# A change to a kernel

A Trainium2 kernel in Tile. Each change is traced through the code before it is run; then its result is given, and at the end why.

## The inputs

From the reference program:

~~~python
D_MODEL = 2048
BATCH = 1
SEQ = 256
DEPTH = 2
CHUNK = 64
N_EVEN = (DEPTH + 1) // 2
N_ODD = DEPTH // 2
D_A = D_MODEL // 2
A_HEADS = 8
A_HEAD_DIM = D_A // A_HEADS
CONV_W = 4
LRU_C = 8.0
D_B = D_MODEL // 2
B_GROUPS = 8
B_GROUP_DIM = D_B // B_GROUPS
B_BLOCK = 128
C_HEADS = 8
C_HEAD_DIM = (D_MODEL // 2) // C_HEADS
D_C = C_HEADS * C_HEAD_DIM
SB_QBLOCK = 128
D_D = D_MODEL // 2
POOL_WINDOWS = (2, 4, 8, 16)
D_GROUPS = len(POOL_WINDOWS)
D_GROUP_DIM = D_D // D_GROUPS
D_FF = -(-8 * D_MODEL // (3 * 256)) * 256
ALPHA = (2 * DEPTH) ** 0.25
BETA = (8 * DEPTH) ** -0.25
EPS = 1e-5
kernel_name = "hybrid_rglru_gmlp_stickbreak_pool_deepnorm"
_first_inputs = setup_inputs
_narrow_inputs = setup_inputs
~~~

The reference program's inputs, by name, type and shape:

~~~text
x: float32 [1, 256, 2048]
c: float32 [1, 2048]
ada_w: float32 [2, 2048, 12288]
ada_b: float32 [2, 12288]
norm_g: float32 [2, 2, 2048]
norm_b: float32 [2, 2, 2048]
ffn_w_gate: float32 [2, 2048, 5632]
ffn_w_up: float32 [2, 2048, 5632]
ffn_w_down: float32 [2, 5632, 2048]
ab_w_in: float32 [1, 2048, 4096]
ab_conv_w: float32 [1, 4, 1024]
ab_conv_b: float32 [1, 1024]
ab_w_r: float32 [1, 8, 128, 128]
ab_b_r: float32 [1, 8, 128]
ab_w_i: float32 [1, 8, 128, 128]
ab_b_i: float32 [1, 8, 128]
ab_lambda: float32 [1, 1024]
ab_vnorm_g: float32 [1, 1024]
ab_vnorm_b: float32 [1, 1024]
ab_w_s: float32 [1, 8, 128, 128]
ab_b_s: float32 [1, 8, 128]
ab_w_out: float32 [1, 2048, 2048]
cd_w_in: float32 [1, 2048, 4096]
cd_w_pool: float32 [1, 4, 256, 256]
cd_pool_scale: float32 [1, 1024]
cd_w_out: float32 [1, 2048, 2048]
~~~

## The kernel

This version passes the check below.

~~~python
from contextlib import ExitStack, nullcontext
import concourse.bass as bass
import concourse.tile as tile
from concourse import bass_utils, mybir
from concourse._compat import with_exitstack
F32 = mybir.dt.float32
F32R = mybir.dt.float32r
AF = mybir.ActivationFunctionType
ALU = mybir.AluOpType
PSUM = bass.MemoryType.PSUM
P = 128
S = 256
D = 2048
KB = D // P
CH = 4
NB = 512
FF = 5632
NPAN = FF // NB
HEADS = 8
ALPHA = 4.0 ** 0.25
EPS = 1e-5
QSCALE = 128.0 ** -0.5
WINDOWS = (2, 4, 8, 16)
RATE_E = 1.0
RAW_GA = (0, 1)
RAW_OUT = (0, 1)
PAD = 16
FOLD = 2
BY_DMA = ('t3', 't4')
_VEC = {}
_off = 0
for _name, _n in (("ng", 48), ("nb", 48), ("cw", 32), ("cb", 8), ("br", 8), ("bi", 8),
                  ("lam", 8), ("bs", 8), ("psc", 8), ("icnt", 16), ("ab", 192)):
    _VEC[_name] = (_off, _off + _n)
    _off += _n
NVEC = _off
@with_exitstack
def trunk_kernel(ctx, tc, I, out):
    nc = tc.nc
    V, A, G, T = nc.vector, nc.scalar, nc.gpsimd, nc.tensor
    def pool(name, bufs, **kw):
        return ctx.enter_context(tc.tile_pool(name=name, bufs=bufs, **kw))
    const = pool("const", 1)
    p_raw = pool("raw", 4)
    p_h = pool("wh", 4)
    p_l = pool("wl", 4)
    p_xs = pool("xs", 4)
    p_res = pool("res", 1)
    p_row = pool("rows", 1)
    p_t = pool("tmp", 2)
    p_d = pool("dram", 2, space=bass.MemoryType.DRAM)
    silc = const.tile([P, D], F32, name="silc")
    nc.sync.dma_start(silc[0:1, :], I["c"])
    vec = const.tile([P, NVEC], F32, name="vec")
    nc.sync.dma_start(vec, I["vec"])
    ident = const.tile([P, P], F32, name="ident")
    negu = const.tile([P, P], F32, name="negu")
    ones = const.tile([P, P], F32, name="ones")
    G.memset(ones, 1.0)
    nones = const.tile([P, P], F32, name="nones")
    G.memset(nones, -1.0)
    mhalf = const.tile([P, 1], F32, name="mhalf")
    G.memset(mhalf, -0.5)
    half = const.tile([P, 1], F32, name="half")
    G.memset(half, 0.5)
    def vc(name, i, n=1):
        a = _VEC[name][0] + i
        return vec[:, a:a + n]
    mark = {"hold": None}
    def after_of(hold):
        return nullcontext() if hold is None else tc.issue_after(hold.ins)
    def split(src, hp, lp, shape, hname, lname):
        h = hp.tile(shape, F32R, name=hname)
        l = lp.tile(shape, F32R, name=lname)
        A.activation(h, src, AF.Copy)
        mark["v"] = V.tensor_tensor(l, src, h, op=ALU.subtract)
        return h, l
    mods = {}
    for l in range(2):
        for s in range(2):
            for nm in ("sc", "sh", "gt"):
                mods[l, s, nm] = const.tile([P, KB], F32, name=f"m{l}{s}{nm}")
    def ada_dot(acc, l, idx, kb):
        w = p_raw.tile([P, D], F32, name="w")
        nc.sync.dma_start(w, I["ada_w"][l, idx, kb])
        with after_of(mark["hold"]):
            for hf in range(2):
                cs = slice(hf * 1024, hf * 1024 + 1024)
                V.scalar_tensor_tensor(w[:, cs], w[:, cs], 1.0, silc[:, cs], op0=ALU.mult, op1=ALU.mult,
                                       accum_out=acc[:, hf:hf + 1])
    def ada_final(acc, l, s, nm, idx, k0, n):
        m = mods[l, s, nm][:, k0:k0 + n]
        V.tensor_tensor(m, acc[:, :, 0], acc[:, :, 1], op=ALU.add)
        bias = vc("ab", (6 * l + idx) * KB + k0, n)
        if nm == "sh":
            V.tensor_tensor(m, m, bias, op=ALU.add)
        else:
            V.scalar_tensor_tensor(m, m, 1.0, bias, op0=ALU.add, op1=ALU.add)
        ln = 2 * l + s - 1
        if nm == "sh" and ln >= 0:
            sc = mods[l, s, "sc"][:, k0:k0 + n]
            t4 = p_t.tile([P, n], F32, name="t4")
            V.tensor_tensor(t4, vc("nb", ln * 16 + k0, n), sc, op=ALU.mult)
            V.tensor_tensor(m, m, t4, op=ALU.add)
            V.tensor_tensor(sc, sc, vc("ng", ln * 16 + k0, n), op=ALU.mult)
    def ada_tiles(l, s, part, q, n=CH):
        for nm, idx in (("sc", 3 * s + 1), ("sh", 3 * s)) if part == "s" else (("gt", 3 * s + 2),):
            acc = p_t.tile([P, n, 2], F32, name="ga")
            for j in range(n):
                ada_dot(acc[:, j], l, idx, n * q + j)
                if j == n - 1:
                    ada_final(acc, l, s, nm, idx, n * q, n)
                yield
    def chain(units):
        for u in units:
            if callable(u):
                u()
            else:
                yield from ada_tiles(*u)
    def drain(gen, n=10 ** 6):
        for _ in range(n):
            if next(gen, 0) == 0:
                return
    def load_raw(src):
        w = p_raw.tile([P, 4, NB], F32, name="w")
        nc.sync.dma_start(w, src)
        return w
    def room_in(*names):
        def get(i):
            pl, name = names[i]
            return pl.tile([P, 2, NB], F32R, name=name)
        return get
    def load_spare(src, tiles):
        w = load_raw(src)
        out_ = []
        for hf in range(2):
            h, l = tiles[2 * hf:2 * hf + 2]
            ws = w[:, 2 * hf:2 * hf + 2]
            A.activation(h, ws, AF.Copy)
            mark["v"] = V.tensor_tensor(l, ws, h, op=ALU.subtract)
            out_.append((h, l))
        return out_
    def load_w(src, hold=None):
        w = load_raw(src)
        with after_of(hold):
            return [split(w[:, 2 * hf:2 * hf + 2], p_h, p_l, [P, 2, NB], "h", "l") for hf in range(2)]
    def products32(bk, x, w, tb, halves, first, last):
        ts = slice(tb * P, tb * P + P)
        for hf in halves:
            for k in (2 * hf, 2 * hf + 1):
                T.matmul(bk, x[:, k, ts], w[:, k], start=first and k == 0, stop=last and k == 3)
    def products(bk, st, hl, tb, halves, first, last):
        xh, xl = st
        ts = slice(tb * P, tb * P + P)
        for hf in halves:
            h, l = hl[hf]
            for j in range(2):
                k = 2 * hf + j
                T.matmul(bk, xh[:, k, ts], h[:, j], start=first and k == 0, stop=False)
                T.matmul(bk, xh[:, k, ts], l[:, j], start=False, stop=False)
                T.matmul(bk, xl[:, k, ts], h[:, j], start=False, stop=last and k == 3)
    psum = {}
    def spread(dst, n, bank, func):
        for i in range(n):
            cs = slice(i * NB, i * NB + NB)
            bk = bank(i)
            T.matmul(bk, ones[0:1, :], dst[0:1, cs], start=True, stop=True)
            A.activation(dst[:, cs], bk, func)
    def open_psum():
        psum["acc"] = pool("psacc", 6, space=PSUM)
        psum["aux"] = pool("psaux", 2, space=PSUM)
    def acc_bank():
        return psum["acc"].tile([P, NB], F32, name="acc")
    def linear(groups, chunks, wsrc, stat, evac, after=None, pump=None, opened=None, close=None,
               raw=None, hold=None, spare=None):
        ng, nch = len(groups), len(chunks)
        total = ng * nch
        tail = 1 if spare is None else 2
        for gi, group in enumerate(groups):
            banks = opened if gi == 0 and opened is not None else {}
            for ci, ch in enumerate(chunks):
                first, last = ci == 0, ci == nch - 1
                left = total - gi * nch - ci
                if first and banks:
                    if last:
                        for tb in range(2):
                            for nb in group:
                                evac(nb, tb, banks[nb, tb])
                    continue
                if close is not None and left == tail + 1 and pump is not None:
                    drain(pump.gen)
                if close is not None and left == tail:
                    rest = chunks[ci:]
                    sts = [stat(gi, c) for c in rest]
                    hls = {nb: [load_spare(wsrc(nb, c), [spare(4 * n + i) for i in range(4)]) if m else load_w(wsrc(nb, c))
                                for m, c in enumerate(rest)] for n, nb in enumerate(group)}
                    def finish(nb, tb):
                        for i in range(tail):
                            products(banks[nb, tb], sts[i], hls[nb][i], tb, range(2), False, i == tail - 1)
                    close(group, finish, banks, evac, tail == 2)
                    break
                st = stat(gi, ch)
                for nb in group:
                    xr = raw(gi, ci, nb) if raw is not None else None
                    held = hold if total - left <= 1 else None
                    hl = load_w(wsrc(nb, ch), held) if xr is None else load_raw(wsrc(nb, ch))
                    flush(mark["v"])
                    for hf in range(2):
                        for tb in range(2):
                            if first and hf == 0:
                                banks[nb, tb] = acc_bank()
                            if xr is None:
                                products(banks[nb, tb], st, hl, tb, (hf,), first, last)
                            else:
                                products32(banks[nb, tb], xr, hl, tb, (hf,), first, last)
                    if last:
                        for tb in range(2):
                            evac(nb, tb, banks[nb, tb])
                    if pump is not None and not (close is not None and left <= tail + 1):
                        mark["hold"] = held
                        pump()
                        mark["hold"] = None
            if after is not None:
                after(gi)
    def xs_split(src):
        return split(src, p_xs, p_xs, [P, CH, S], "xh", "xl")
    def transposed(src, n):
        pt = psum["aux"].tile([P, n, P], F32, name="aux")
        for i in range(n):
            T.transpose(pt[:, i], src[:, i * P:(i + 1) * P], ident)
        return pt
    def rows(l, s):
        rg = p_row.tile([P, D], F32, name="rg")
        nc.sync.dma_start(rg, I["norm_g"][l, s:s + 1, :].partition_broadcast(P))
        rb = p_row.tile([P, D], F32, name="rb")
        nc.sync.dma_start(rb, I["norm_b"][l, s:s + 1, :].partition_broadcast(P))
        return rg, rb
    gates = {}
    def gate_rows(l, s):
        gb = p_row.tile([P, D], F32, name="gb")
        pt = psum["aux"].tile([KB, P], F32, name="aux")
        T.transpose(pt, mods[l, s, "gt"], ident)
        g16 = p_t.tile([KB, P], F32, name="g16")
        A.activation(g16, pt, AF.Copy)
        if l == 0 and s == 0:
            for c in range(4):
                pt = psum["aux"].tile([P, CH, P], F32, name="aux")
                for j in range(CH):
                    k = CH * c + j
                    T.matmul(pt[:, j], ident[0:KB, k:k + 1].to_broadcast([KB, P]), g16, start=True, stop=True)
                A.activation(gb[:, c * NB:c * NB + NB], pt, AF.Copy)
            gates[l, s] = gb
            return
        gd = p_d.tile([1, D], F32, name="gd")
        nc.sync.dma_start(gd.rearrange("o (k p) -> (o k) p", p=P), g16)
        nc.sync.dma_start(gb, gd.partition_broadcast(P))
        gates[l, s] = gb
    def make_resid(x, key, stats):
        def evac(nb, tb, bk, between=None, now=False):
            cs = slice(nb * NB, nb * NB + NB)
            e = p_t.tile([P, NB], F32, name="t512")
            V.tensor_tensor(e, bk, gates[key][:, cs], op=ALU.mult)
            if between is not None:
                between()
            def rest():
                V.scalar_tensor_tensor(x[:, tb, cs], x[:, tb, cs], ALPHA, e, op0=ALU.mult, op1=ALU.add)
                V.bn_stats(stats[tb][:, nb], x[:, tb, cs])
            if now:
                rest()
            else:
                later.append(rest)
        return evac
    later = []
    def flush(behind):
        if later:
            with tc.issue_after(behind.ins):
                for f in later:
                    f()
            later.clear()
    def norm_stats(stats):
        mv = p_t.tile([P, 2], F32, name="mv")
        V.bn_aggr(mv, stats)
        rs = p_t.tile([P, 1], F32, name="rs")
        V.tensor_scalar(rs, mv[:, 1:2], EPS, None, op0=ALU.add)
        G.tensor_tensor(rs, rs, mhalf, op=ALU.pow)
        return mv[:, 0:1], rs
    ENGINES = {nc.vector.engine, nc.scalar.engine, nc.tensor.engine}
    def normalize(l, s, x, stats, group2, src2, once, now=range(4)):
        nl, ns = (l, 1) if s == 0 else (1, 0)
        Gc, Bc = mods[nl, ns, "sc"], mods[nl, ns, "sh"]
        r = {"xs": []}
        def xn(tb, c):
            cs = slice(c * NB, c * NB + NB)
            return V.tensor_scalar(x[:, tb, cs], x[:, tb, cs], *r[tb], op0=ALU.subtract, op1=ALU.mult)
        def affine(hx, tb, c):
            pt = transposed(x[:, tb, c * NB:c * NB + NB], 4)
            for j in range(CH):
                k = 4 * c + j
                if j >= 4:
                    V.tensor_scalar(hx[:, j], pt[:, j], Gc[:, k:k + 1], Bc[:, k:k + 1], op0=ALU.mult, op1=ALU.add)
                else:
                    A.activation(hx[:, j], pt[:, j], AF.Identity, scale=Gc[:, k:k + 1], bias=Bc[:, k:k + 1])
        def halves(hx, tb, c):
            ts = slice(tb * P, tb * P + P)
            h, l_ = r["xs"][c]
            A.activation(h[:, :, ts], hx, AF.Copy)
            r["end"] = V.tensor_tensor(l_[:, :, ts], hx, h[:, :, ts], op=ALU.subtract)
        def chunk(tb, c):
            hx = p_t.tile([P, CH, P], F32, name="t512")
            affine(hx, tb, c)
            halves(hx, tb, c)
        def close(group, finish_, banks, evac, early):
            n0, n1 = group
            with tc.manual_schedule(engines=ENGINES):
                for nb, tb in ((n0, 0), (n1, 0), (n0, 1)) + (() if early else ((n1, 1),)):
                    finish_(nb, tb)
                evac(n0, 0, banks[n0, 0], now=True)
                evac(n1, 0, banks[n1, 0], now=True)
                r[0] = norm_stats(stats[0])
                if early:
                    xn(0, 0)
                    xn(0, 1)
                    evac(n0, 1, banks[n0, 1], now=True)
                else:
                    evac(n0, 1, banks[n0, 1], lambda: xn(0, 0), now=True)
                r["xs"] = [(p_xs.tile([P, CH, S], F32R, name="xh"), p_xs.tile([P, CH, S], F32R, name="xl"))
                           for _ in range(4)]
                ws = {nb: load_raw(src2(nb, 0)) for nb in group2}
                nb2 = r["banks"] = {}
                hx = p_t.tile([P, CH, S], F32, name="hx0", bufs=1)
                affine(hx[:, :, 0:P], 0, 0)
                if early:
                    finish_(n1, 1)
                evac(n1, 1, banks[n1, 1], now=True)
                r[1] = norm_stats(stats[1])
                r["hold"] = xn(1, 0)
                if not early:
                    xn(0, 1)
                xn(1, 1)
                for nb in group2:
                    nb2[nb, 0] = acc_bank()
                    products32(nb2[nb, 0], hx, ws[nb], 0, range(1), True, once)
                    if nb == group2[1]:
                        affine(hx[:, :, P:S], 1, 0)
                    products32(nb2[nb, 0], hx, ws[nb], 0, range(1, 2), True, once)
                if 1 in now:
                    chunk(0, 1)
                for nb in group2:
                    nb2[nb, 1] = acc_bank()
                    products32(nb2[nb, 1], hx, ws[nb], 1, range(2), True, once)
                    if 1 in now and nb == group2[0]:
                        chunk(1, 1)
                halves(hx[:, :, 0:P], 0, 0)
                halves(hx[:, :, P:S], 1, 0)
            for c in (2, 3):
                for tb in range(2):
                    with tc.issue_after(r["end"].ins):
                        xn(tb, c)
                    if c in now:
                        chunk(tb, c)
        r["close"], r["chunk"] = close, chunk
        return r
    def residual(x, rg, rb, part):
        tb = part // 2
        with tc.issue_after(mark["v"].ins):
            for c in (2 * (part % 2), 2 * (part % 2) + 1):
                cs = slice(c * NB, c * NB + NB)
                V.tensor_tensor(x[:, tb, cs], x[:, tb, cs], rg[:, cs], op=ALU.mult)
                V.tensor_tensor(x[:, tb, cs], x[:, tb, cs], rb[:, cs], op=ALU.add)
    def ffn_src(l):
        def src(nb, ch):
            pan, up = divmod(nb, 2)
            return (I["wu"] if up else I["wg"])[l, pan, ch]
        return src
    def product(bk, st, hl, first, last=False):
        xh, xl = st
        for hf in range(2):
            h, l = hl[hf]
            for j in range(2):
                k = 2 * hf + j
                T.matmul(bk, xh[:, k], h[:, j], start=first and k == 0, stop=False)
                T.matmul(bk, xh[:, k], l[:, j], start=False, stop=False)
                T.matmul(bk, xl[:, k], h[:, j], start=False, stop=last and k == 3)
    def put(st, v):
        A.activation(st[0], v, AF.Copy)
        V.tensor_tensor(st[1], v, st[0], op=ALU.subtract)
    def fold_tokens(pool_, xs, room):
        sx = [pool_.tile([P, 3, CH, P], F32R, name=n) for n in ("sxh", "sxl")]
        t0, t1 = slice(0, P), slice(P, S)
        def view(c, ts):
            return xs[c][0][:, :, ts], xs[c][1][:, :, ts]
        a21, a11, s, a = (room[i // 2][:, 2 * (i % 2):2 * (i % 2) + 2].rearrange("p a (c d) -> p (a c) d", d=P) for i in range(4))
        x11, x12, x22, s3 = view(0, t0), view(1, t0), view(1, t1), view(0, t1)
        s1, s2, s4 = ((sx[0][:, i], sx[1][:, i]) for i in range(3))
        V.tensor_tensor(a21, *s3, op=ALU.add)
        V.tensor_tensor(a11, *x11, op=ALU.add)
        V.tensor_tensor(a, *x22, op=ALU.add)
        V.tensor_tensor(s, a21, a, op=ALU.subtract)
        put(s1, s)
        V.tensor_tensor(s, s, a11, op=ALU.subtract)
        put(s2, s)
        V.tensor_tensor(a, *x12, op=ALU.add)
        V.tensor_tensor(a, a, s, op=ALU.add)
        put(s4, a)
        V.tensor_tensor(a21, a11, a21, op=ALU.subtract)
        return x11, x12, x22, s1, s2, s3, s4, a21
    def folded(src, pans, xs, tokens, emit):
        x11, x12, x22, s1, s2, s3, s4, a21 = tokens
        put(s3, a21)
        def halves_of(w):
            return [split(w[:, 2 * hf:2 * hf + 2], p_h, p_l, [P, 2, NB], "h", "l") for hf in range(2)]
        def plain(bks, w, c, first, last):
            hl = halves_of(w)
            for hf in range(2):
                for tb in range(2):
                    products(bks[tb], xs[c], hl, tb, (hf,), first, last)
        def t512(name="t512"):
            return p_t.tile([P, NB], F32, name=name)
        def transient():
            return psum["aux"].tile([P, NB], F32, name="aux")
        done = []
        def flush_panel():
            for f in done:
                f()
            done.clear()
        for pan in pans:
            g, u = 2 * pan, 2 * pan + 1
            b11 = load_raw(src(g, 0))
            b12 = p_row.tile([P, 4, NB], F32, name="rg")
            nc.sync.dma_start(b12, src(u, 0))
            m1 = transient()
            product(m1, x11, halves_of(b11), True, True)
            c11 = t512("sg0")
            A.activation(c11, m1, AF.Copy)
            be, bd = acc_bank(), acc_bank()
            V.tensor_tensor(b11, b11, b12, op=ALU.add)
            b22 = load_raw(src(u, 1))
            if "t3" in BY_DMA:
                G.dma_start(b12, src(u, 1), accum_op=ALU.add)
            plain((be, bd), load_raw(src(u, 2)), 2, True, False)
            flush_panel()
            m5 = transient()
            product(m5, s1, halves_of(b11), True, True)
            t = p_row.tile([P, 4, NB], F32, name="rb")
            V.tensor_tensor(t, b11, b22, op=ALU.add)
            m6 = transient()
            product(m6, s2, halves_of(t), True, True)
            if "t4" in BY_DMA:
                G.dma_start(t, src(g, 1), accum_op=ALU.add)
            c21 = t512("sg1")
            V.tensor_tensor(c21, c11, m6, op=ALU.add)
            c12 = t512()
            V.tensor_tensor(c12, m5, c21, op=ALU.subtract)
            bb, ba = acc_bank(), acc_bank()
            plain((bb, ba), load_raw(src(g, 2)), 2, True, False)
            if "t3" not in BY_DMA:
                V.tensor_tensor(b12, b12, b22, op=ALU.add)
            product(be, s4, halves_of(b22), False)
            m7 = transient()
            product(m7, s3, halves_of(b12), True, True)
            V.tensor_tensor(c21, c21, m7, op=ALU.add)
            c22 = t512()
            V.tensor_tensor(c22, c12, m7, op=ALU.subtract)
            plain((be, bd), load_raw(src(u, 3)), 3, False, True)
            V.tensor_tensor(c12, c12, be, op=ALU.add)
            V.tensor_tensor(c22, c22, bd, op=ALU.add)
            b21 = load_raw(src(g, 1))
            product(bb, x12, halves_of(b21), False)
            if "t4" not in BY_DMA:
                V.tensor_tensor(t, t, b21, op=ALU.add)
            product(ba, x22, halves_of(t), False)
            plain((bb, ba), load_raw(src(g, 3)), 3, False, True)
            for tb, (sg, up, bk) in enumerate(((c11, c12, bb), (c21, c22, ba))):
                V.tensor_tensor(sg, sg, bk, op=ALU.add)
                A.activation(sg, sg, AF.Silu)
                V.tensor_tensor(sg, sg, up, op=ALU.mult)
                done.append(lambda pan=pan, tb=tb, sg=sg: emit(pan, tb, sg))
        flush_panel()
    def ffn(l, ln, resid, x, pump, passes, finish):
        xs = ln["xs"]
        with tc.tile_pool(name=f"hid{l}", bufs=1) as p_hid:
            hid = [p_hid.tile([P, CH, S], F32, name=f"hid{c}") for c in range(NPAN)]
            sil = {}
            def slot(pan):
                return pan if passes is None else (pan - 1) % NPAN
            def evac_gu(nb, tb, bk, part=None):
                pan, up = divmod(nb, 2)
                if not up:
                    sg = p_t.tile([P, NB], F32, name=f"sg{tb}")
                    if part is None:
                        A.activation(sg, bk, AF.Silu)
                    else:
                        V.tensor_tensor(sg, part, bk, op=ALU.add)
                        A.activation(sg, sg, AF.Silu)
                    sil[tb] = sg
                    return
                sg = sil[tb]
                if part is None:
                    V.tensor_tensor(sg, sg, bk, op=ALU.mult)
                else:
                    V.tensor_tensor(part, part, bk, op=ALU.add)
                    V.tensor_tensor(sg, sg, part, op=ALU.mult)
                emit(pan, tb, sg)
            def emit(pan, tb, sg):
                pt = transposed(sg, 4)
                nc.any.tensor_copy(hid[slot(pan)][:, :, tb * P:(tb + 1) * P], pt)
            src = ffn_src(l)
            p0 = 0
            if passes is not None:
                p0 = 5
                groups = [(2 * p, 2 * p + 1) for p in range(p0)]
                def part(nb, tb):
                    return hid[nb][:, 2 * tb:2 * tb + 2].rearrange("p a b -> p (a b)")
                def stash(nb, tb, bk):
                    A.activation(part(nb, tb), bk, AF.Copy)
                def add(nb, tb, bk):
                    V.tensor_tensor(part(nb, tb), part(nb, tb), bk, op=ALU.add)
                def final(nb, tb, bk):
                    evac_gu(nb, tb, bk, part(nb, tb))
                for ch in range(4):
                    linear(groups, (ch,), src, lambda gi, c: xs[c], (stash, add, add, final)[ch],
                           pump=passes[ch] if ch < 3 else pump, opened=ln["banks"] if ch == 0 else None, hold=ln["hold"] if ch == 0 else None)
                    if ch < 3:
                        drain_all(passes[ch])
            p1 = FOLD if l else NPAN
            parts = {gi: range(4 * gi // min(4, p1 - p0), 4 * (gi + 1) // min(4, p1 - p0)) for gi in range(min(4, p1 - p0))}
            def after(gi):
                for part in parts.get(gi, ()):
                    resid(part)
                if l and gi == 0:
                    tokens.extend(fold_tokens(p_hid, xs, hid[9:11]))
            tokens = []
            linear([(2 * p, 2 * p + 1) for p in range(p0, p1)], range(4), src, lambda gi, ch: xs[ch], evac_gu,
                   after=after, pump=pump if l == 0 else None, opened=ln["banks"] if p0 == 0 else None,
                   hold=ln["hold"] if p0 == 0 else None)
            if p1 < NPAN:
                folded(src, range(p1, NPAN), xs, tokens, emit)
            rg, rb = rows(l, 1)
            if l == 0:
                gate_rows(l, 1)
            else:
                pump = Hook(pump, {18: lambda: gate_rows(l, 1)})
            stats = [p_t.tile([P, 4, 6], F32, name=f"st{tb}") for tb in range(2)]
            res, close = finish(stats, rg, rb)
            linear([(0, 1), (2, 3)], range(NPAN), lambda nb, ch: I["wd"][l, nb, ch],
                   lambda gi, ch: xs_split(hid[slot(ch)]), make_resid(x, (l, 1), stats),
                   pump=pump, close=close, spare=room_in(*((p_hid, f"hid{i}") for i in range(8))))
        return res
    def out_proj(l, y, x, w, pump, room, now=range(4)):
        late_rows = []
        if l:
            gate_rows(l, 0)
        stats = [p_t.tile([P, 4, 6], F32, name=f"st{tb}") for tb in range(2)]
        ys = {}
        def stat(gi, ch):
            if ch not in ys:
                ys[ch] = xs_split(y[ch])
            return ys[ch]
        nxt = ffn_src(l)
        ln = normalize(l, 0, x, stats, (0, 1), nxt, l == 0, now)
        linear([(0, 1), (2, 3)], (2, 3, 0, 1), lambda nb, ch: w[nb, ch], stat, make_resid(x, (l, 0), stats), pump=pump,
               close=ln["close"], spare=room_in(*room) if room else None,
               raw=lambda gi, ci, nb: y[(2, 3, 0, 1)[ci]] if l == 0 and gi == 0 and 2 * ci + nb in RAW_OUT else None)
        def resid(part):
            if part == 0:
                late_rows.extend(rows(l, 0))
            residual(x, *late_rows, part)
        return ln, resid
    def lru_rate():
        n = HEADS
        lam = vc("lam", 0, n)
        w = const.tile([P, 7, n], F32, name="lru")
        ab, gs, s1, s2, pl, rate, decay = (w[:, i] for i in range(7))
        V.scalar_tensor_tensor(ab, lam, -1.0, lam, op0=ALU.mult, op1=ALU.max)
        A.activation(gs, ab, AF.Sigmoid, scale=-1.0)
        V.tensor_scalar(s1, gs, -1.0, 2.0, op0=ALU.mult, op1=ALU.add)
        V.reciprocal(s1, s1)
        V.tensor_tensor(s1, s1, gs, op=ALU.mult)
        V.tensor_tensor(s2, s1, s1, op=ALU.mult)
        V.tensor_scalar(pl, s2, 1.0 / 17, None, op0=ALU.mult)
        for k in (15, 13, 11, 9, 7, 5, 3):
            V.scalar_tensor_tensor(pl, pl, 1.0 / k, s2, op0=ALU.add, op1=ALU.mult)
        V.scalar_tensor_tensor(pl, pl, 1.0, s1, op0=ALU.add, op1=ALU.mult)
        V.tensor_scalar(ab, lam, -1.0, 0.0, op0=ALU.mult, op1=ALU.max)
        V.tensor_scalar(pl, pl, 8.0, None, op0=ALU.mult)
        V.scalar_tensor_tensor(rate, ab, 4.0, pl, op0=ALU.mult, op1=ALU.add)
        V.tensor_scalar(decay, rate, -2.0, None, op0=ALU.mult)
        return rate, decay
    def mixer_ab(pump):
        with ExitStack() as st:
            p1 = st.enter_context(tc.tile_pool(name="ab1", bufs=1))
            y = [p1.tile([P, CH, S], F32, name=f"y{c}") for c in range(4)]
            scr = p_res.tile([P, 2, D], F32, name="x")
            vg = scr[:, 0].rearrange("p (a b) -> p a b", a=2)
            wri = scr[:, 1].rearrange("p (g h e) -> p g h e", g=2, h=HEADS)
            wst = p1.tile([P, HEADS, P], F32, name="wst")
            rg = p_row.tile([P, 1024], F32, name="rg")
            rb = p_row.tile([P, 1024], F32, name="rb")
            ug = p1.tile([P, 2, 1024], F32, name="ug")
            vst = [p_t.tile([P, 2, 6], F32, name=f"vs{tb}") for tb in range(2)]
            xat, xs = {}, []
            src = lambda nb, ch: I["w_ab"][nb, ch]
            xa_sb = [y[j].rearrange("p (t a) b -> p t (a b)", t=2) for j in range(2)]
            dst = {7: vg[:, :, NB:], 4: ug[:, :, 0:NB], 5: ug[:, :, NB:]}
            with tc.tile_pool(name="pshead", bufs=1, space=PSUM) as p8, tc.tile_pool(name="hraw", bufs=3) as p_hr:
                head = [(nb, tb) for nb in (0, 1, 6) for tb in range(2)]
                banks = {k: p8.tile([P, NB], F32, name=f"hd{k[0]}{k[1]}") for k in head}
                def stream(nb, ch):
                    hl = load_w(src(nb, ch))
                    for tb in range(2):
                        bk = p8.tile([P, NB], F32, name=f"hs{tb}")
                        products(bk, xs[ch], hl, tb, range(2), True, True)
                        d = dst[nb][:, tb]
                        if ch == 0:
                            A.activation(d, bk, AF.Copy)
                        else:
                            V.tensor_tensor(d, d, bk, op=ALU.add)
                        if ch == 3:
                            A.activation(d, d, AF.Gelu_apprx_tanh)
                spread(silc, 4, lambda i: p8.tile([P, NB], F32, name=f"hs{i % 2}"), AF.Silu)
                for kb in range(KB):
                    ch, k = divmod(kb, CH)
                    xt = y[ch]
                    ada = ada_tiles(0, 0, "s", kb, 1)
                    if kb == 0:
                        drain(ada)
                    if kb == 4:
                        rate = lru_rate()
                    if k == 0:
                        nc.sync.dma_start(xt, I["xT"][:, 4 * ch:4 * ch + 4])
                    w = p_hr.tile([P, 3, NB], F32, name="w")
                    nc.sync.dma_start(w, I["w_hd"][kb])
                    drain(ada)
                    sc, sh = (mods[0, 0, n][:, kb:kb + 1] for n in ("sc", "sh"))
                    V.tensor_scalar(xt[:, k], xt[:, k], sc, sh, op0=ALU.mult, op1=ALU.add)
                    for i, (nb, tb) in enumerate(head):
                        T.matmul(banks[nb, tb], xt[:, k, tb * P:tb * P + P], w[:, i // 2], start=kb == 0, stop=kb == KB - 1)
                    if k == 3:
                        xs.append(xs_split(xt))
                    elif ch > 0:
                        stream((7, 4, 5)[k], ch - 1)
                nc.sync.dma_start(ident, I["ident"])
                nc.sync.dma_start(negu, I["negu"])
                nc.sync.dma_start(rg[0:1, :], I["vn_g"])
                nc.sync.dma_start(rb[0:1, :], I["vn_b"])
                for row in (rg, rb):
                    spread(row, 2, lambda i: p8.tile([P, NB], F32, name=f"hs{i % 2}"), AF.Copy)
                for nb, tb in head:
                    if nb < 2:
                        A.activation(xa_sb[nb][:, tb], banks[nb, tb], AF.Copy)
                    else:
                        A.activation(vg[:, tb, 0:NB], banks[nb, tb], AF.Gelu_apprx_tanh)
                for nb in (7, 4, 5):
                    stream(nb, 3)
                    pump()
                nc.sync.dma_start(wri[:, 0], I["w_r"])
                nc.sync.dma_start(wri[:, 1], I["w_i"])
                nc.sync.dma_start(wst, I["w_s"])
                G.memset(wst[64:P, :, 0:64], 0.0)
            open_psum()
            p2 = st.enter_context(tc.tile_pool(name="ab2", bufs=1))
            def rg_lru(j):
                xa = xat[j]
                xc = p2.tile([P, CH, S], F32, name="xc")
                for i in range(CH):
                    h = 4 * j + i
                    A.activation(xc[:, i], xa[:, i, 0:S], AF.Identity, scale=vc("cw", h), bias=vc("cb", h))
                    for k in range(1, 4):
                        V.scalar_tensor_tensor(xc[:, i], xa[:, i, k:k + S], vc("cw", 8 * k + h), xc[:, i],
                                               op0=ALU.mult, op1=ALU.add)
                rt = p2.tile([P, CH, S], F32, name="rt")
                ii = p2.tile([P, CH, S], F32, name="ii")
                ra = p2.tile([P, CH, S], F32, name="ra")
                for i in range(CH):
                    h = 4 * j + i
                    pr = psum["aux"].tile([P, 2, S], F32, name="aux")
                    for g in range(2):
                        T.matmul(pr[:, g], wri[:, g, h], xc[:, i], start=True, stop=True)
                    A.activation(rt[:, i], pr[:, 0], AF.Sigmoid, bias=vc("br", h))
                    end = A.activation(ii[:, i], pr[:, 1], AF.Sigmoid, bias=vc("bi", h))
                with tc.issue_after(end.ins):
                    for i in range(CH):
                        h = 4 * j + i
                        A.activation(ra[:, i], rt[:, i], AF.Exp, scale=rate[1][:, h:h + 1])
                        A.activation(rt[:, i], rt[:, i], AF.Tanh, scale=rate[0][:, h:h + 1])
                V.tensor_tensor(ii, ii, xc, op=ALU.mult)
                A.activation(rt, rt, AF.Sqrt)
                V.scalar_tensor_tensor(rt, ra, 1.0, rt, op0=ALU.add, op1=ALU.mult)
                V.tensor_tensor(ii, ii, rt, op=ALU.mult)
                for i in range(CH):
                    V.tensor_tensor_scan(y[j][:, i], ra[:, i], ii[:, i], 0.0, op0=ALU.mult, op1=ALU.add)
            def evac(nb, tb, bk):
                j = nb - 2
                ts = slice(tb * P, tb * P + P)
                e = p_t.tile([P, NB], F32, name="t512")
                A.activation(e, bk, AF.Gelu_apprx_tanh)
                pt = transposed(e, 4)
                V.tensor_tensor(y[j][:, :, ts], y[j][:, :, ts], pt, op=ALU.mult)
            def spatial(j):
                for tb in range(2):
                    pt = psum["aux"].tile([P, CH, P], F32, name="aux")
                    for i in range(CH):
                        g = 4 * j + i
                        T.matmul(pt[:, i], wst[:, g], vg[:, tb, g * P:(g + 1) * P], start=True, stop=True)
                    e = p_t.tile([P, CH, P], F32, name="t512")
                    for i in range(CH):
                        g = 4 * j + i
                        V.scalar_tensor_tensor(e[:, i], pt[:, i], vc("bs", g), ug[:, tb, g * P:(g + 1) * P],
                                               op0=ALU.add, op1=ALU.mult)
                    pt = transposed(e.rearrange("p a b -> p (a b)"), 4)
                    A.activation(y[2 + j][:, :, tb * P:(tb + 1) * P], pt, AF.Copy)
            def conv_in(j):
                xat[j] = p2.tile([P, CH, 3 + S], F32, name=f"xat{j}")
                G.memset(xat[j][:, :, 0:3], 0.0)
                for tb in range(2):
                    pt = transposed(xa_sb[j][:, tb], 4)
                    A.activation(xat[j][:, :, 3 + tb * P:3 + tb * P + P], pt, AF.Copy)
            def v_norm():
                for tb in range(2):
                    for j in range(2):
                        V.bn_stats(vst[tb][:, j], vg[:, tb, j * NB:(j + 1) * NB])
                    mean, rs = norm_stats(vst[tb])
                    V.scalar_tensor_tensor(vg[:, tb], vg[:, tb], mean, rg, op0=ALU.subtract, op1=ALU.mult)
                    V.scalar_tensor_tensor(vg[:, tb], vg[:, tb], rs, rb, op0=ALU.mult, op1=ALU.add)
            todo = {1: lambda: (conv_in(0), conv_in(1)), 2: lambda: rg_lru(0), 4: v_norm,
                    5: lambda: (spatial(0), spatial(1)), 6: lambda: rg_lru(1)}
            count = [0]
            def pump2():
                count[0] += 1
                pump()
                if count[0] in todo:
                    todo[count[0]]()
            linear([(2, 3)], (2, 3, 0, 1), src, lambda gi, ch: xs[ch], evac, pump=pump2,
                   raw=lambda gi, ci, nb: y[2 + ci] if ci < 2 and 2 * ci + nb - 2 in RAW_GA else None)
            x = p_res.tile([P, 2, D], F32, name="x")
            nc.sync.dma_start(x, I["x"])
            return x, out_proj(0, y, x, I["w_ab_out"], pump, (), (0,))
    def mixer_cd(ln, x, resid, pump):
        xs = ln["xs"]
        with tc.tile_pool(name="cd1", bufs=1) as p1, tc.tile_pool(name="cd2", bufs=2) as p2:
            y = [p1.tile([P, CH, S], F32, name=f"y{c}") for c in range(4)]
            qt, kt, vt, late = {}, {}, {}, []
            rows_ = {}
            def load_pool():
                wp = p_row.tile([P, 4, 2, S], F32, name="rg")
                nc.sync.dma_start(wp, I["w_pool"])
                rows_["wp"] = wp
                rows_["v"] = p_row.tile([P, 2, 2, NB], F32, name="rb")
            pt_ = {}
            def pooling(j):
                px = pt_[j]
                for i in range(2):
                    g = 2 * j + i
                    w = WINDOWS[g]
                    src = px[:, 2 * i:2 * i + 2]
                    cur = src
                    sh = 1
                    while sh < w:
                        nx = p2.tile([P, 2, PAD + S], F32, name="win")
                        V.tensor_tensor(nx[:, :, 2 * sh - 1:], cur[:, :, 2 * sh - 1:],
                                        cur[:, :, sh - 1:PAD + S - sh], op=ALU.add)
                        cur = nx
                        sh *= 2
                    pp = p2.tile([P, 2, S], F32, name="pp")
                    V.scalar_tensor_tensor(pp, cur[:, :, PAD:], 1.0 / w, src[:, :, PAD:], op0=ALU.mult, op1=ALU.subtract)
                    n = w - 1
                    for k in range(2):
                        V.tensor_tensor(pp[:, k, 0:n], cur[:, k, PAD:PAD + n], vc("icnt", 0, n), op=ALU.mult)
                    V.tensor_tensor(pp[:, :, 0:n], pp[:, :, 0:n], src[:, :, PAD:PAD + n], op=ALU.subtract)
                    pr = psum["aux"].tile([P, 2, S], F32, name="aux")
                    for e in range(2):
                        for k in range(2):
                            T.matmul(pr[:, e], rows_["wp"][:, g, k, e * P:(e + 1) * P], pp[:, k], start=k == 0, stop=k == 1)
                    for e in range(2):
                        A.activation(y[2 + j][:, 2 * i + e], pr[:, e], AF.Copy, scale=vc("psc", 2 * g + e))
            def attention(j, hs):
                Q, K, VT = qt[j], kt[j], vt[j]
                zs, bs = [], []
                for i in hs:
                    pz = psum["aux"].tile([P, 384], F32, name="aux")
                    T.matmul(pz[:, 0:S], K[:, i, 0:P], Q[:, i], start=True, stop=True)
                    T.matmul(pz[:, S:384], K[:, i, P:S], Q[:, i, P:S], start=True, stop=True)
                    z = p2.tile([P, 384], F32, name="z")
                    A.activation(z, pz, AF.Copy)
                    th = p2.tile([P, 384], F32, name="th")
                    A.activation(th, z, AF.Tanh, scale=0.5)
                    V.scalar_tensor_tensor(th, th, -1.0, th, op0=ALU.mult, op1=ALU.max)
                    zs.append(z)
                    bs.append(th)
                for n, i in enumerate(hs):
                    z, sp = zs[n], bs[n]
                    A.activation(sp, sp, AF.Ln, scale=0.5, bias=half)
                    V.scalar_tensor_tensor(sp, z, 0.0, sp, op0=ALU.max, op1=ALU.subtract)
                    mask(sp)
                    pz = psum["aux"].tile([P, 384], F32, name="aux")
                    T.matmul(pz[:, 0:P], negu, sp[:, 0:P], start=True, stop=True)
                    T.matmul(pz[:, P:S], negu, sp[:, P:S], start=True, stop=False)
                    T.matmul(pz[:, P:S], nones, sp[:, S:384], start=False, stop=True)
                    T.matmul(pz[:, S:384], negu, sp[:, S:384], start=True, stop=True)
                    V.tensor_tensor(z, z, pz, op=ALU.add)
                for n, i in enumerate(hs):
                    w = zs[n]
                    A.activation(w, w, AF.Exp)
                    mask(w)
                    o = psum["aux"].tile([P, S], F32, name="aux")
                    T.matmul(o[:, 0:P], VT[:, 0, i * P:(i + 1) * P], w[:, 0:P], start=True, stop=True)
                    T.matmul(o[:, P:S], VT[:, 0, i * P:(i + 1) * P], w[:, P:S], start=True, stop=False)
                    T.matmul(o[:, P:S], VT[:, 1, i * P:(i + 1) * P], w[:, S:384], start=False, stop=True)
                    A.activation(y[j][:, i], o, AF.Copy)
            def mask(t):
                for c in (0, S):
                    G.affine_select(t[:, c:c + P], t[:, c:c + P], pattern=[[1, P]], compare_op=ALU.is_gt, fill=0.0,
                                    base=0, channel_multiplier=-1)
            def evac(nb, tb, bk):
                kind, j = divmod(nb, 2)
                ts = slice(tb * P, tb * P + P)
                if kind == 2:
                    if tb == 0:
                        vt[j] = rows_["v"][:, j]
                    A.activation(vt[j][:, tb], bk, AF.Copy)
                    if tb == 1:
                        late.append(("a", j))
                    return
                e = p_t.tile([P, NB], F32, name="t512")
                if kind == 0:
                    A.activation(e, bk, AF.Copy, scale=QSCALE)
                else:
                    A.activation(e, bk, AF.Copy)
                pt = transposed(e, 4)
                if kind == 3:
                    if tb == 0:
                        pt_[j] = p1.tile([P, CH, PAD + S], F32, name=f"pt{j}")
                        G.memset(pt_[j][:, :, 0:PAD], 0.0)
                    V.tensor_copy(pt_[j][:, :, PAD + tb * P:PAD + tb * P + P], pt)
                    if tb == 1:
                        late.append(("p", j))
                else:
                    dst, nm = (qt, "q") if kind == 0 else (kt, "k")
                    if tb == 0:
                        dst[j] = p1.tile([P, CH, S], F32, name=f"{nm}t{j}")
                    V.tensor_copy(dst[j][:, :, ts], pt)
            def after(gi):
                n = count[0]
                if gi == 0:
                    load_pool()
                    todo.update({n + 2: lambda: pooling(0), n + 5: lambda: pooling(1), **{n + 7 + i: (lambda i=i: resid(i)) for i in range(4)}})
                elif gi == 1:
                    todo.update({n + 1: lambda: attention(0, (0, 1)), n + 4: lambda: attention(0, (2, 3))})
                else:
                    attention(1, (0, 1))
                    attention(1, (2, 3))
            todo, count = {}, [0]
            def pump2():
                count[0] += 1
                pump()
                if count[0] in todo:
                    todo[count[0]]()
            linear([(6, 7), (0, 2, 4), (1, 3, 5)], range(4), lambda nb, ch: I["w_cd"][nb, ch],
                   lambda gi, ch: xs[ch], evac, after=after, pump=pump2, opened=ln["banks"], hold=ln["hold"])
            return out_proj(1, y, x, I["w_cd_out"], pump, [(p1, n) for n in ("y0", "y1", "y2", "y3", "qt0", "qt1", "kt0", "kt1")])
    class Hook:
        def __init__(self, pump, todo):
            self.gen, self.pump, self.todo, self.count = pump.gen, pump, todo, 0
        def __call__(self):
            self.count += 1
            self.pump()
            if self.count in self.todo:
                self.todo[self.count]()
    class Pump:
        def __init__(self, units, rate):
            self.gen, self.rate, self.owed = chain(units), rate, 0.0
        def __call__(self):
            self.owed += self.rate
            while self.owed >= 1:
                drain(self.gen, 1)
                self.owed -= 1
    def drain_all(p):
        drain(p.gen)
    G1, G2, S2 = ([(0, "g", q) for q in range(4)], [(1, "g", q) for q in range(4)], [(1, "s", q) for q in range(4)])
    S1 = [(0, "s", q) for q in range(4)]
    def units(l, *lists):
        return [(l,) + u for li in lists for u in li]
    early = Pump(units(0, G1) + [lambda: gate_rows(0, 0)] + units(0, S2[:1]), RATE_E)
    rest = Pump(units(0, G2) + units(1, S1, G1), 0.65)
    late = Pump(units(1, S2), 0.84)
    last = Pump(units(1, G2), 1.0)
    x, (ln, resid) = mixer_ab(early)
    drain_all(early)
    def next_chunk(q):
        return Pump(units(0, S2[q:q + 1]) + [lambda: (ln["chunk"](0, q), ln["chunk"](1, q))], 1.0)
    mid = [next_chunk(q) for q in (1, 2, 3)]
    def finish0(stats, rg, rb):
        n = normalize(0, 1, x, stats, (6, 7), lambda nb, ch: I["w_cd"][nb, ch], False)
        return (n, lambda part: residual(x, rg, rb, part)), n["close"]
    ln1, resid = ffn(0, ln, resid, x, rest, mid, finish0)
    drain_all(rest)
    ln2, resid = mixer_cd(ln1, x, resid, late)
    drain_all(late)
    def finish1(stats, rg, rb):
        def tail(tb):
            mean, rs = norm_stats(stats[tb])
            cols = [slice(c * NB, c * NB + NB) for c in range(4)]
            for c, cs in enumerate(cols):
                V.scalar_tensor_tensor(x[:, tb, cs], x[:, tb, cs], mean, rg[:, cs], op0=ALU.subtract, op1=ALU.mult)
                if c:
                    finish(tb, rs, cols[c - 1])
            finish(tb, rs, cols[3])
        def finish(tb, rs, cs):
            V.scalar_tensor_tensor(x[:, tb, cs], x[:, tb, cs], rs, rb[:, cs], op0=ALU.mult, op1=ALU.add)
            nc.sync.dma_start(out[tb * P:(tb + 1) * P, cs], x[:, tb, cs])
        def close(group, finish_, banks, evac, early):
            n0, n1 = group
            with tc.manual_schedule(engines=ENGINES):
                for tb in range(2):
                    for nb in group:
                        finish_(nb, tb)
                evac(n0, 0, banks[n0, 0], now=True)
                evac(n1, 0, banks[n1, 0], now=True)
                tail(0)
                evac(n0, 1, banks[n0, 1], now=True)
                evac(n1, 1, banks[n1, 1], now=True)
                tail(1)
        return None, close
    ffn(1, ln2, resid, x, last, None, finish1)
    drain_all(last)
def _layout(i):
    import numpy as np
    f = {k: np.asarray(v) for k, v in i.items()}
    def wt(w):
        k, n = w.shape
        return w.reshape(k // 512, 4, P, n // NB, NB).transpose(3, 0, 2, 1, 4)
    def cols(v):
        return v.reshape(-1, P).T
    r = {"c": f["c"]}
    r["ada_w"] = f["ada_w"].transpose(0, 2, 1).reshape(2, 6, KB, P, D)
    ng, nb_ = f["norm_g"].reshape(4, D)[:3], f["norm_b"].reshape(4, D)[:3]
    icnt = np.broadcast_to((np.float32(1.0) / np.arange(1, 17, dtype=np.float32))[None], (P, 16))
    r["vec"] = np.concatenate(
        [cols(ng), cols(nb_), cols(f["ab_conv_w"]), cols(f["ab_conv_b"]), cols(f["ab_b_r"]),
         cols(f["ab_b_i"]), cols(f["ab_lambda"]), cols(f["ab_b_s"]), cols(f["cd_pool_scale"]), icnt, cols(f["ada_b"])], axis=1)
    r["ident"] = np.eye(P, dtype=np.float32)
    r["negu"] = -np.tril(np.ones((P, P), np.float32))
    x = f["x"][0]
    r["x"] = x.reshape(2, P, D).transpose(1, 0, 2)
    r["xT"] = x.T.reshape(KB, P, S).transpose(1, 0, 2)
    r["norm_g"], r["norm_b"] = f["norm_g"], f["norm_b"]
    r["vn_g"], r["vn_b"] = f["ab_vnorm_g"], f["ab_vnorm_b"]
    r["w_r"] = f["ab_w_r"][0].transpose(1, 0, 2)
    r["w_i"] = f["ab_w_i"][0].transpose(1, 0, 2)
    r["w_s"] = f["ab_w_s"][0].transpose(2, 0, 1)
    r["w_pool"] = f["cd_w_pool"][0].reshape(4, 2, P, 256).transpose(2, 0, 1, 3)
    wi = f["ab_w_in"][0]
    r["w_hd"] = np.concatenate([wi[:, :1024], wi[:, 3072:3584]], axis=1).reshape(KB, P, 3, NB)
    r["w_ab"], r["w_ab_out"] = wt(f["ab_w_in"][0]), wt(f["ab_w_out"][0])
    r["w_cd"], r["w_cd_out"] = wt(f["cd_w_in"][0]), wt(f["cd_w_out"][0])
    for n, s in (("wg", "ffn_w_gate"), ("wu", "ffn_w_up"), ("wd", "ffn_w_down")):
        r[n] = np.stack([wt(f[s][0]), wt(f[s][1])])
    return {k: np.ascontiguousarray(v) for k, v in r.items()}
def kernel(**inputs):
    import concourse.bacc as bacc
    arrays = _layout(inputs)
    nc = bacc.Bacc("TRN2", target_bir_lowering=False, num_devices=1, dynamic_dma_scratch_size=1024)
    aps = {n: nc.dram_tensor(f"in_{n}", a.shape, mybir.dt.from_np(a.dtype), kind="ExternalInput").ap()
           for n, a in arrays.items()}
    out = nc.dram_tensor("out_y", (S, D), F32, kind="ExternalOutput").ap()
    with tile.TileContext(nc) as tc:
        trunk_kernel(tc, aps, out)
    r = bass_utils.run_bass_kernel_spmd(nc, [{f"in_{n}": a for n, a in arrays.items()}], core_ids=[0])
    return r.results[0]["out_y"].reshape(1, S, D)
~~~

## The check

Each version is built for the chip and then run in the instruction-level simulator with its race detector on. The run must end, and the outputs must be finite and agree with the reference within bounds. A version can fail by a data race, a semaphore race, a deadlock, NaN or inf, wrong values, a read of memory that it has not written, or a refusal by the build. The simulator fills memory that was never written with NaN and refuses most reads of bytes that still belong to an earlier tile. Tile gives a tile its slot at its first write; tiles of one tag take their slots in the order in which the code first writes them, while other ready work may be reordered; a deadlock over slots is found when the kernel is built. The race detector takes semaphore waits and drains, with what follows from them, as order. Queue order serves between TensorE's matmuls and transposes, except in the row-tile case below; on another engine it does not order a compute instruction's write after an earlier compute instruction's read, whatever the distance. It also counts as data races, when nothing orders them, two engines on one PSUM bank and 32-partition quadrant, reads included; two matmuls from different row tiles of one tiling mode into one bank and quadrant; and two Pool instructions in which different Q7 cores both read or both write the same 16 partitions, the cores being counted from each operand's start partition. A wait on an engine's compute instruction covers its earlier compute instructions. Most reads of SBUF or PSUM bytes last written under another tensor's name are refused, padding included.

## Change 1, to the kernel above

~~~diff
--- before.py
+++ after.py
@@ -288,7 +288,7 @@
     def normalize(l, s, x, stats, group2, src2, once, now=range(4)):
         nl, ns = (l, 1) if s == 0 else (1, 0)
         Gc, Bc = mods[nl, ns, "sc"], mods[nl, ns, "sh"]
-        r = {"xs": []}
+        r = {"xs": [], "hold": None}
         def xn(tb, c):
             cs = slice(c * NB, c * NB + NB)
             return V.tensor_scalar(x[:, tb, cs], x[:, tb, cs], *r[tb], op0=ALU.subtract, op1=ALU.mult)
@@ -331,13 +331,17 @@
                 affine(hx[:, :, 0:P], 0, 0)
                 if early:
                     finish_(n1, 1)
+                else:
+                    xn(0, 1)
+                    for nb in group2:
+                        nb2[nb, 0] = acc_bank()
+                        products32(nb2[nb, 0], hx, ws[nb], 0, range(2), True, once)
                 evac(n1, 1, banks[n1, 1], now=True)
                 r[1] = norm_stats(stats[1])
-                r["hold"] = xn(1, 0)
-                if not early:
-                    xn(0, 1)
-                xn(1, 1)
-                for nb in group2:
+                if early:
+                    r["hold"] = xn(1, 0)
+                    xn(1, 1)
+                for nb in group2 if early else ():
                     nb2[nb, 0] = acc_bank()
                     products32(nb2[nb, 0], hx, ws[nb], 0, range(1), True, once)
                     if nb == group2[1]:
@@ -345,6 +349,10 @@
                     products32(nb2[nb, 0], hx, ws[nb], 0, range(1, 2), True, once)
                 if 1 in now:
                     chunk(0, 1)
+                if not early:
+                    xn(1, 0)
+                    xn(1, 1)
+                    affine(hx[:, :, P:S], 1, 0)
                 for nb in group2:
                     nb2[nb, 1] = acc_bank()
                     products32(nb2[nb, 1], hx, ws[nb], 1, range(2), True, once)
@@ -740,6 +748,9 @@
         with tc.tile_pool(name="cd1", bufs=1) as p1, tc.tile_pool(name="cd2", bufs=2) as p2:
             y = [p1.tile([P, CH, S], F32, name=f"y{c}") for c in range(4)]
             qt, kt, vt, late = {}, {}, {}, []
+            upper = p1.tile([P, 2, P], F32, name="upper")
+            G.memset(upper, float("inf"))
+            G.affine_select(upper, upper, pattern=[[0, 2], [1, P]], compare_op=ALU.is_gt, fill=0.0, base=0, channel_multiplier=-1)
             rows_ = {}
             def load_pool():
                 wp = p_row.tile([P, 4, 2, S], F32, name="rg")
@@ -808,9 +819,8 @@
                     T.matmul(o[:, P:S], VT[:, 1, i * P:(i + 1) * P], w[:, S:384], start=False, stop=True)
                     A.activation(y[j][:, i], o, AF.Copy)
             def mask(t):
-                for c in (0, S):
-                    G.affine_select(t[:, c:c + P], t[:, c:c + P], pattern=[[1, P]], compare_op=ALU.is_gt, fill=0.0,
-                                    base=0, channel_multiplier=-1)
+                d = t.rearrange("p (a b) -> p a b", b=P)[:, 0:3:2]
+                V.tensor_tensor(d, d, upper, op=ALU.min)
             def evac(nb, tb, bk):
                 kind, j = divmod(nb, 2)
                 ts = slice(tb * P, tb * P + P)
~~~

### Trace

1. Hunks in order.
 - `r = {"xs": [], "hold": None}`: dictionary default.
 - `close`, first part: when not `early`, `xn(0, 1)` and the tb 0 `products32` of `group2` move before `evac(n1, 1)`; the old loop and the `hold` assignment become early-only. Touches tag `acc` (6 PSUM banks), `hx0`, `ws`, `x`.
 - `close`, second part: when not `early`, `xn(1, 0)`, `xn(1, 1)` and `affine(hx[:, :, P:S], 1, 0)` follow.
 - `mixer_cd`: new tile `upper` [128, 2, 128] F32 in pool `cd1`, a Pool memset of inf and a Pool `affine_select`.
 - `mask`: two Pool selects become one Vector `min` on columns 0:128 and 256:384.

2. Which calls take the non-early branch? `close(..., tail == 2)`, and `tail` is 1 only for `spare is None`. `out_proj(0, ...)` passes `room=()`, so `spare` is None: not early. `out_proj(1, ...)` passes eight rooms and `ffn` always passes `spare`: early. `finish1` has its own `close`, which is untouched. The reorder therefore affects one call: l=0, s=0, `once` True, `now=(0,)`, `group2=(0, 1)`.

3. With `hold` None, can a reader fail on `.ins`? `ln["hold"]` goes to `linear(hold=...)`, then `load_w(..., held)` and `mark["hold"]`. Both end in `after_of`, which returns `nullcontext()` for None. In the early calls `r["hold"] = xn(1, 0)` is still set. What is lost is a same-engine ordering edge for layer 0's second panel (nb 2 and 3). Data order is still traced from the tile accesses, and `h`/`l` slots are still first written in code order, so the edge protected no bytes.

4. Early branch: `finish_(n1,1)`, evac, stats, `xn(1,0)`, `xn(1,1)`, then `for nb in group2 if early else ()`, which parses as a loop over the conditional expression. `xn(0,1)` already ran earlier in that branch. The instruction sequence equals the old one.

5. Non-early branch by hand. All four `finish_` calls run; evac (2,0), (3,0); `r[0]`; evac (2,1) with `xn(0,0)` in between; xs tiles; two `ws` loads; `affine` of hx columns 0:128. Then `xn(0, 1)` rewrites x[:, 0, 512:1024]. Is its input final? Both tb 0 evacs of this group ran with `now=True`, and `norm_stats(stats[0])` has read all four blocks. `r[0]` exists. The later `evac(n1, 1)` touches x[:, 1, ...] only.

6. PSUM slots. Out_proj's group 0 uses four `acc` banks, all evacuated. Its group 1 holds four. At the new `acc_bank()` calls (2,0), (3,0), (2,1) have been read, and only (3,1) is still unread. Even counting all four as held, 4 + 2 = 6 fits, so there is no wait on the later evac. The tb 1 banks need two more; by then the V reads of group 1 precede in order. No cycle appears. Vector reading (3,1) while TensorE writes the new pair is on different banks, since two live tiles never share one.

7. `products32(..., range(2), True, once)`: k = 0..3, start at k=0, stop at k=3, the same flags as the old split calls. It reads `hx[:, k, 0:128]`, written by the affine just before, and `ws[nb]`, loaded above. The accumulation group is one per bank.

8. `1 in now` is False here, so `chunk` is skipped. Then `norm_stats(stats[1])` has set `r[1]` before `xn(1,0)`. The affine transposes x[:, 1, 0:512] and fills hx[:, :, 128:256] before the tb 1 `products32` reads it. `halves` runs last and sets `r["end"]`. `next_chunk(1)` later calls `chunk(0,1)` and `chunk(1,1)`, whose xn inputs now exist: `xn(0,1)` and `xn(1,1)` both issued.

9. Space of `upper`: 1024 bytes per partition. Outer pools: const 12832, raw 32768, wh+wl 32768, xs 32768, res 16384, rows 24576, tmp 18304, sum 170400. In `mixer_cd`: y 16384, q/k 16384, pt 8704, upper 1024, cd2 2·(2176+2048+1536+1536)=14592, sum 57088; total 227488. The cap is a little under 229376−1024=228352, leaving about 700. The unchanged layer-1 FFN holds 11·4096 + 2·6144 = 57344, which is 256 more, and it builds. So it fits.

10. `upper` contents. `pattern=[[0, 2], [1, P]]`, multiplier −1: the value j − p, kept where > 0, else 0. So inf strictly above, 0 elsewhere, in both halves; this is the predicate the old select used. Both instructions are on Pool from partition 0, so each core meets only its own partitions, and Tile places the wait. The memset precedes every read.

11. `mask` operand: t is [128, 384]; the view is [128, 3, 128] and `0:3:2` selects blocks 0 and 2, size 2, the old c=0 and c=256. Shapes match `upper`. Both inputs are SBUF F32 starting at partition 0, so no quadrant mismatch, and output is in place at equal addresses.

12. Is `min` equal to the select? Kept entries: min(v, inf)=v. Masked entries: min(v, 0), which is 0 only if v ≥ 0. For `sp`: th becomes |tanh|, Ln of a value in [0.5, 1] is ≤ 0, and max(z,0) minus it is ≥ 0; a rounding residue below 0 would be about 1e-7 and harmless. For `w`: Exp ≥ 0, so `min` with 0 gives 0. No NaN source: all 384 columns of z and th are written by the matmuls and activations.

13. Does inf itself fail? Only `min` reads it, never a product or a matmul, and each result is the other finite operand. The select must keep rather than multiply by zero; its `fill` form suggests a choice. Whether the simulator or builder objects to a stored inf constant is not stated by the Trainium skill. This remains the open risk.

14. Neighbours of the mask: Ln on ScalarE, two Vector ops, then TensorE. A Vector read after a Vector write needs a semaphore by the Trainium skill's VectorE page, and Tile traces it. The removed Pool instructions take only their own waits with them.

15. Weighing: the reorder keeps all data producers ahead of consumers, fits six banks, and space is bounded by the FFN peak. The riskiest new access is the inf tile, closed for values by `V.tensor_tensor(d, d, upper, op=ALU.min)`. A pass is expected, with a non-finite complaint as the main alternative.

Verdict before the run: it passes the check (chance of passing: 71 in 100).

### Result

The version produced NaN or inf.

~~~text
NonfiniteError: upper_7966 has 32768 nonfinite elements, 100%
~~~

## Trying a fix

Step 13 left this open: the stored inf is itself refused. `upper_7966` holds 128·2·128 = 32768 elements, and 100% nonfinite fits the output of `G.memset(upper, float("inf"))`, before the select writes zeros. A repair needs a finite ceiling above every kept value.

~~~diff
--- before.py
+++ after.py
@@ -750,5 +750,5 @@
             qt, kt, vt, late = {}, {}, {}, []
             upper = p1.tile([P, 2, P], F32, name="upper")
-            G.memset(upper, float("inf"))
+            G.memset(upper, 3.0e38)
             G.affine_select(upper, upper, pattern=[[0, 2], [1, P]], compare_op=ALU.is_gt, fill=0.0, base=0, channel_multiplier=-1)
             rows_ = {}
~~~

The memset now stores a finite fp32 number, and the select leaves 3.0e38 or 0. Finite `sp` and `w` values lie far below the ceiling, so `min` keeps them, while masked nonnegative values still become 0. Space, shapes and order are unchanged. The remaining risk is a later fault in the new `mask` or small negative residues of `sp` in masked places; the message already comes from the simulated run, after the build. Chance of passing: 90 in 100.

The patched version passed the check.

The run confirms that a finite ceiling passes; the patched version was not run on a chip. The patch only quiets the check: for every score up to 3.0e38, `min` gives what it gave with inf. It gives up kept values above 3.0e38, which would now be clamped, but no overlap and no part of the change. The reorder in `close` passed along with it, untested alone. The code shows no other stored inf.

## Why change 1 failed

The rule comes from the message: inf in an intermediate tile that an instruction reads can fail as much as in an output. The check lists "NaN or inf" without limiting it to outputs. Before the change, the selects in `mask` wrote `fill=0.0` straight into the scores, so no infinite constant was stored.

A chip would likely not be harmed: storing inf is an ordinary write, and `min(v, inf)` is `v` by fp32 arithmetic. How the select treats inf on a chip is not run.

The trace in hindsight. Step 13 went wrong. It asked "Does inf itself fail?" and answered from the consumers: "Only `min` reads it, never a product or a matmul, and each result is the other finite operand." That assumed the check judges only what inf does to later values. The quoted words also leave out a reader: `affine_select` reads `upper` in place, inf included, before any `min` does. The printed check asks that the outputs be finite and, apart from that, lists "NaN or inf" among the failures without naming outputs. That wording alone does not say that intermediate tiles are examined; the message shows it. Read that way, the version fails on every schedule, whatever `min` does with the inf: `affine_select` reads `upper` in place before it. The step did keep a refusal of the stored constant as the open risk, but step 15 ranked it as an alternative to a pass, though the check's own wording gave ground to expect the failure.

The space count of step 9 recounts correctly: the const sum 12832, the outer pools 170400, `mixer_cd` at 57088, about 700 bytes left, and the layer-1 FFN 256 bytes larger. The reorder in steps 2 to 8 is not what failed, and the patched version keeps it.

To carry over. When a change writes a mask or constant tile with an infinite value, check which instructions read that tile, in place ones included, against a checker that refuses inf on the way, not only whether its readers give finite results.
